# A change to a kernel

A Trainium2 kernel in raw Bass. Each change is traced through the code before it is run; then its result is given, and at the end why.

## The inputs

From the reference program:

~~~python
D_MODEL = 1024
BATCH = 1
SEQ = 256
DEPTH = 1
CONV_W = D_MODEL
CONV_K = 3
M_HEADS = 8
M_V = D_MODEL
M_DV = M_V // M_HEADS
M_DK = M_DV // 2
M_QK = M_HEADS * M_DK
QK_CONV_K = 4
CHUNK = 64
P_HEADS = 8
N_KEYS = 128
N_EXPERTS = N_KEYS * N_KEYS
P_TOPK = 16
P_DQ = 256
P_DKH = P_DQ // 2
P_BLOCK = 128
EPS = 1e-6
_IN_SIZES = (CONV_W, CONV_W, CONV_W, M_QK, M_QK, M_V, M_V, M_HEADS, M_HEADS, D_MODEL, D_MODEL)
IN_WIDTH = sum(_IN_SIZES)
SPLIT_IDX = tuple(int(s) for s in np.cumsum(_IN_SIZES)[:-1])
HEAD_DIM = 64
N_ATTN_HEADS = 8
ATTN_WIDTH = N_ATTN_HEADS * HEAD_DIM
LRU_WIDTH = D_MODEL - ATTN_WIDTH
N_LRU_BLOCKS = 8
LRU_BLOCK = LRU_WIDTH // N_LRU_BLOCKS
MIX_WIDTH = ATTN_WIDTH + LRU_WIDTH
IN_WIDTH_2 = 3 * ATTN_WIDTH + 2 * LRU_WIDTH
CONV_WIDTH = 4
LRU_C = 8.0
D_FF = 4 * D_MODEL
BLOCK_Q = 128
_drawn_inputs = setup_inputs
def setup_inputs(seed=0):
    out = dict(first_inputs(seed))
    for name, value in second_inputs(seed + 1).items():
        if name != "x":
            out[name + "_2"] = value
    return out
def setup_inputs(seed=0):
    import zlib
    import numpy as np
    out = dict(_drawn_inputs(seed))
    spreads = {}
    factors = {'norm1_pre': 2.814,
     'norm1_post': 3.609,
     'b_igate': 64.0,
     'mh_norm_w': 6.229,
     'norm2_post': 8.0,
     'norm1_g_2': 4.39,
     'conv_b_2': 6.39,
     'b_rg_2': 37.788,
     'b_ig_2': 31.492,
     'q_norm_g_2': 8.0,
     'k_norm_g_2': 8.0,
     'norm2_g_2': 9.342}
    for name, (base, spread) in spreads.items():
        noise = np.random.default_rng([zlib.crc32(name.encode()), seed]).standard_normal(out[name].shape)
        drawn = base * np.exp(spread * noise) if base else spread * noise
        out[name] = __import__('jax').numpy.asarray(drawn.astype(out[name].dtype))
    for name, factor in factors.items():
        out[name] = (out[name] * factor).astype(out[name].dtype)
    return out
~~~

## The kernel

This version passes the check below. Parts that the changes do not touch are left out, as marked.

~~~python
import numpy as np
import concourse.bass as bass
from concourse import mybir
from contextlib import ExitStack
f32 = mybir.dt.float32
bf16 = mybir.dt.bfloat16
f32r = mybir.dt.float32r
u32 = mybir.dt.uint32
ALU = mybir.AluOpType
AF = mybir.ActivationFunctionType
AX = mybir.AxisListType
EPS = 1e-6
NEG = -1.0e30
LOWEST = -3.4e38
T, D = 256, 1024
NS = 5
NB = 3
NG = 11
NGB = 8
H2 = [slice(0, 512), slice(512, 1024)]
class Own:
# ... lines 22 to 25 left out
    def inc(self, s=None, value=None):
        s = self.order if s is None else s
        self.counts[s.name] = self.counts.get(s.name, 0) + 1
        assert value is None or value == self.counts[s.name], (s.name, value, self.counts[s.name])
        self.now = (s, self.counts[s.name])
        return s, 1
# ... lines 32 to 35 left out
def plan_loads():
# ... lines 37 to 62 left out
    for nm, key, c0 in rest:
        plan(nm, key, 0, c0, 8, "cols")
# ... lines 65 to 81 left out
    at = {(name[0], 2 * name[1] + c): n for n, (name, i, c, kind) in enumerate(chunks)}
    behind = {chunks[at[place] + 2][1]: step for step, place in enumerate(ADA_AT)}
    moved, ordered = {}, []
    for i, load in enumerate(loads):
# ... lines 86 to 92 left out
def lay_out(inputs):
    packed = np.empty((len(LOADS), 128, 2048), np.float32)
    for i, (_, key, r0, c0, blocks, cols) in enumerate(LOADS):
# ... lines 96 to 99 left out
    rows_uv = np.concatenate([np.asarray(inputs["peer_u"][0]), np.asarray(inputs["peer_v"][0])], axis=1)
    return {"weights": packed, "w_if": np.ascontiguousarray(w_if), "peer_uv": rows_uv}
def build_program(nc, A, out):
    ctx = ExitStack()
    def sem(name):
        return ctx.enter_context(nc.semaphore(name))
    def sb(name, shape, dt=f32):
        return ctx.enter_context(nc.sbuf_tensor(name, shape, dt))
    loads, chunks = LOADS, CHUNKS
    load_at = {o[0]: i for i, o in enumerate(loads)}
    chunk_at = {}
    for n, (name, i, c, kind) in enumerate(chunks):
# ... lines 112 to 118 stand in the diff
        "x", "params0", "params1", "gate_bias", "w_if", "block_diag", "norm_bcast", "norms2", "out")]
    s_chunk, s_tr, s_ada0, s_adaR, s_gate, s_mlb, s_mlqk, s_mlo, s_score, s_comb, s_lgt, s_cum, s_val, s_lrug, s_first = [
        sem("s_" + n) for n in ("chunk", "transposed", "ada0_mm", "ada_mm", "gates_mm", "ml_bcast", "ml_qk", "ml_out",
                                "score_mm", "combine", "logits", "cums", "values", "lru_gates", "first_half")]
    (s_act, s_hi, s_fhi, s_nsq, s_nsd, s_cs, s_h, s_pad, s_silu, s_gx, s_v, s_mlw, s_hm, s_c, s_sig, s_sgm, s_sk, s_q,
     s_sct, s_ex, s_gelu, s_dg, s_lamx, s_v2, s_xl, s_rgt, s_w1, s_a2s, s_glg, s_relu, s_k0, s_xn) = [sem("s_" + n) for n in (
# ... lines 125 to 127 left out
    (s_vec, s_lov, s_flv, s_pc, s_acc, s_var, s_nrm, s_S1, s_hv, s_conv, s_gpre, s_gr, s_cols, s_mlW, s_mlS, s_den,
     s_accR, s_adab, s_u, s_ya, s_m1, s_mix, s_x1, s_y1, s_ei, s_dot, s_wgt, s_lamv, s_lam, s_qkt, s_xlc, s_qk2,
     s_idb, s_clip, s_spl, s_la, s_a2, s_lin, s_gl, s_lrum, s_gsq, s_xo, s_nmax, s_nbr, s_h2s, s_hu, s_rd, s_ei8) = [sem("s_" + n) for n in (
        "vec", "lo_vec", "feat_lo", "params", "ada0_acc", "var", "normed", "S1", "h_vec", "conv", "gate_pre",
        "gate_rows", "gate_cols", "ml_W", "ml_S", "den", "ada_acc", "ada_bc", "u", "ya", "m1", "mix", "x1", "y1n",
        "ei", "dot", "wgt", "lam_v", "lam", "qk_t", "xl_conv", "qkT2", "ident_b", "logit_clip", "softplus", "log_a",
        "a2", "lru_in", "gl", "lru_mul", "g_sq", "xo", "neg_max", "norm_bcast_read", "h2_done", "h_gained", "rstd_diag", "first_experts")]
    s_pool, s_flp, s_id, s_const, s_wbd, s_iu = [sem("s_" + n) for n in (
        "pool", "mix_lo", "ident", "consts", "wbd0", "iu")]
    def counted(*steps):
        at = {}
        for name, n in steps:
            for i in range(n):
                at[name, i] = len(at) + 1
        return at
    TR = counted(("p0", 1), ("x", 4), ("gates", 1), ("p1", 1), ("hm", 8), ("sk", 2), ("h2", 2), ("skb", 2), ("h2b", 2), ("h3", 4), ("qk2", 4),
                 ("h4", 4))
    FHI = counted(("h", 4), ("wif", 1), ("ya", 8), ("ym", 8), ("mix", 8), ("h2", 4), ("h3", 4), ("val_a", 4),
                  ("lru", 2), ("val_b", 4), ("h4", 4), ("g", 32))
    FLV = counted(("h", 4), ("h2", 4), ("h3", 4), ("val", 8), ("h4", 4))
    FLP = counted(("wif", 1), ("ya", 8), ("ym", 8), ("mix", 8), ("lru", 2), ("g", 32))
    NORM = counted(("x", 2), ("hm", 1), ("y1", 2), ("h2", 2), ("y2a", 1), ("h3a", 1), ("y2b", 1), ("h3b", 1), ("q2", 2),
                   ("k2", 2), ("h4", 2))
    SQ = counted(("x", 2), ("y1", 4), ("h2", 4), ("y2a", 2), ("h3a", 2), ("y2b", 2), ("h3b", 2), ("q2", 2), ("k2", 2),
                 ("h4", 4))
    NORM |= {(m, a): NORM[m + "ab"[a], 0] for m in ("y2", "h3") for a in range(2)}
    SQ |= {(m, 2 * a + j): SQ[m + "ab"[a], j] for m in ("y2", "h3") for a in range(2) for j in range(2)}
    TR |= {(m, 2 + i): TR[m + "b", i] for m in ("sk", "h2") for i in range(2)}
    for table in (TR, FHI, FLV):
        table |= {("h4", 2 * a + g): table["h4", 0] + 2 * g + a for g in (1, 0) for a in (1, 0)}
    FIRST = counted(("wo1", 1), ("q", 2), ("y2", 1), ("wp", 1))
# ... lines 159 to 176 stand in the diff
        return s_ring[SLOT[i]], 16 * SLOT[:i + 1].count(SLOT[i])
    ring = [sb(f"ring{i}", [128, 2048]) for i in range(NS)]
    whi = [sb(f"whi{i}", [128, 1024], f32r) for i in range(NB)]
    wlo = [sb(f"wlo{i}", [128, 1024], f32r) for i in range(NB)]
    xs = sb("xs", [128, 2, D])
    bc0 = sb("bc0", [128, D])
# ... lines 183 to 190 stand in the diff
    cs = sb("cs", [128, 8])
    sm = sb("sm", [128, 160])
    gb = sb("gb", [8, 2])
    tri = sb("tri", [128, 2, 128])
    warm = sb("warm", [128, 2])
    iota16 = sb("iota16", [128, 16])
    mneg = sb("mneg", [128, 128], bf16)
    identb = sb("identb", [128, 128], bf16)
    banks = [ctx.enter_context(nc.psum_tensor(f"bank{i}", [128, 512], f32)) for i in range(8)]
    stage = ExitStack()
    def st(name, shape, dt=f32):
        return stage.enter_context(nc.sbuf_tensor(name, shape, dt))
# ... lines 203 to 211 left out
    xn = st("xn", [128, 2, D])
    gates = st("gates", [8, 4, T])
    ones8 = st("ones8", [8, T])
    scr = st("scr", [128, 1664])
    accd = st("accd", [128, 2, 1024])
    nb = st("nb", [128, D])
# ... lines 218 to 223 stand in the diff
    hfh = feats.enter_context(nc.sbuf_tensor("hfh", [128, 8, T], f32r))
    hfl = feats.enter_context(nc.sbuf_tensor("hfl", [128, 8, T], f32r))
    h2t = st("h2t", [128, 2, D])
    qT = st("qT", [128, 2, T])
# ... lines 228 to 230 left out
    rx = st("rx", [128, 3, 40])
    pku = st("pku", [128, 64], u32)
    ei = st("ei", [128, 2, 128], u32)
# ... lines 234 to 239 stand in the diff
    mxl = st("mxl", [128, 8, T], f32r)
    qk_t = st("qk_t", [128, 2, 2, 512])
    v2 = st("v2", [128, 2, 512])
# ... lines 243 to 261 left out
    bc = [bc0[:, :], bcs[:, 1, :], bcs[:, 0, :], bcs[:, 2, :]]
# ... lines 263 to 281 left out
    P0 = [(0, rows(A["c"][0])), (8, rows(A["b_ada"][0])), (56, rows(A["norm1_pre"][0])),
          (64, A["conv_a_w"][0].rearrange("j (r p) -> (j r) p", p=128)),
          (88, A["conv_qk_w"][0].rearrange("j (r p) -> (j r) p", p=128))]
    P1 = [(0, rows(A["norm1_post"][0])), (8, rows(A["mh_norm_w"][0])), (16, rows(A["norm2_pre"][0])),
          (24, rows(A["norm2_post"][0])), (32, rows(A["norm1_g_2"][0])),
          (40, A["conv_w_2"][0].rearrange("j (r p) -> (j r) p", p=128)), (56, rows(A["conv_b_2"][0])),
          (60, rows(A["b_rg_2"][0])), (64, rows(A["b_ig_2"][0])), (68, rows(A["lru_lambda_2"][0])),
          (72, rows(A["norm2_g_2"][0]))]
# ... lines 290 to 300 stand in the diff
        if kind == "cols":
            v = s[:, :, 128 * c:128 * c + 128]
        elif kind == "rows":
            v = s[:, 2 * c:2 * c + 2, :]
        elif kind == "wide":
            v = s[:, :, 512 * c:512 * c + 512]
        else:
            v = s[:, c:c + 1, :]
        hi = whi[n % NB][:, :].rearrange("p (a b) -> p a b", a=v.shape[1])
        lo = wlo[n % NB][:, :].rearrange("p (a b) -> p a b", a=v.shape[1])
# ... lines 311 to 317 stand in the diff
        o = Own(s_chunk)
        frees = [()] * 8
        def bank(b):
# ... lines 321 to 323 left out
        def transposes(pb, srcs, n, *mark):
            for i, src in enumerate(srcs):
                r = e.transpose(pb[:, n * i:n * i + n], src, ident[0:src.shape[0], 0:src.shape[0]])
            r.then_inc(*o.inc(s_tr, TR[mark]))
        def split_done(n):
            e.wait_ge(s_hi, n + 1)
            e.wait_ge(s_lov, n + 1)
# ... lines 331 to 334 left out
        def product(name, f, b, xh, xl_, by_k=None):
# ... lines 336 to 343 left out
            e.wait_ge(s_lov, n + 1)
# ... lines 345 to 347 left out
        def part(n, k0, two, xh, xl_, start, stop, by_k=None, first=None, between=None):
# ... lines 349 to 356 left out
            def lows(a):
                e.wait_ge(s_lov, n + 1)
# ... lines 359 to 363 left out
            if first:
                lows(0).then_inc(*o.inc(s_first, first))
# ... lines 366 to 376 left out
        def scaled_features(a, src, pb, g, mark, shifted=False):
# ... lines 378 to 386 left out
        transposes(banks[7], [rows0[0:120, :]], 120, "p0", 0)
# ... lines 388 to 437 left out
        pb = bank(7)
# ... lines 439 to 447 left out
        transposes(bank(6), [rows1[0:82, :]], 82, "p1", 0)
# ... lines 449 to 476 left out
        def ada_sum(sec):
            e.wait_ge(s_accR, 4 * sec + 4)
            for half in range(2):
# ... lines 480 to 482 left out
                frees[6 + half] = ((s_adab, 2 * sec + half + 1),)
# ... lines 484 to 525 left out
        for f in range(8):
            product("wm", f, f % 4, yh, yl, None if f else ym_ready)
            frees[f % 4] = ((s_mix, f + 1),)
# ... lines 529 to 534 left out
        token_product("wo1", 0, 1, hh, hl, first=FIRST["wo1", 0])
        for i, b in enumerate((4, 5, 0, 1)):
# ... lines 537 to 539 left out
        def keys(g):
            transposes(bank(2 + g % 2), [slot(n_sk)[:, 4 * g + f, :] for f in range(4)], 128, "sk", g)
            frees[2 + g % 2] = ((s_sk, g + 1),)
        keys(0)
# ... lines 544 to 550 stand in the diff
            pb = bank(3)
            e.wait_ge(s_q, Q_DONE[h, 1])
            half_scores(h, 0, pb, 0)
            half_scores(h, 1, pb, 256).then_inc(*o.inc(s_score, SC_DONE[h, 1]))
            frees[3] = ((s_sct, SC_DONE[h, 1]),)
        def twice(v):
            return v.unsqueeze(1).to_broadcast([128, 2, 128])
        def query(g):
            product("wq", g, g % 3, hfh, hfl)
            frees[g % 3] = ((s_q, g + 3),)
        def shifts(two):
            e.wait_ge(s_adab, 4)
            for g in range(2):
                pb = bank(two[g])
                for i in range(4):
                    k = 4 * g + i
                    e.matmul(pb[:, 128 * i:128 * i + 128], bcs[:, 1, 128 * k:128 * k + 128], ident[:, :], start=i == 0,
                             stop=False, skip_group_check=True)
        def features(a, two):
            for g in range(2):
                e.wait_ge(s_hu, 2 * a + g + 1)
                e.wait_ge(s_rd, a + 1)
                scaled_features(a, h2t[:, a, :], banks[two[g]], g, "h2", True)
                frees[two[g]] = ((s_flv, FLV["h2", 2 * a + g]),)
        def first_scores(c, b):
            pb = bank(b)
            e.wait_ge(s_sk, 1)
            e.wait_ge(s_q, 1 + c)
            e.matmul(pb[:, 0:128], qT[:, c, 0:128], skT[:, c, :], start=True, stop=True).then_inc(*o.inc(s_score, 1 + c))
            frees[b] = ((s_sct, 1 + c),)
# ... lines 581 to 587 left out
        for c in range(2):
            hi, lo = split_done(WQ0 + c)
            q = bank(c)[:, 0:256].rearrange("p (r t) -> p r t", r=2)
            for k in range(8):
                e.wait_ge(s_fhi, FHI["h2", k // 4])
                e.wait_ge(s_flv, FLV["h2", k // 4])
# ... lines 594 to 599 left out
            r.then_inc(*o.inc(s_first, FIRST["q", c]))
            frees[c] = ((s_q, 1 + c),)
# ... lines 602 to 604 left out
        for f in range(2):
            e.wait_ge(s_fhi, FHI["h2", 3])
            e.wait_ge(s_flv, FLV["h2", 3])
            query(f)
        pb = bank(2)
        e.wait_ge(s_q, Q_DONE[0, 1])
        half_scores(0, 1, pb, 0).then_inc(*o.inc(s_score, SC_DONE[0, 1]))
        frees[2] = ((s_sct, SC_DONE[0, 1]),)
# ... lines 613 to 618 stand in the diff
                pb = bank(two[g])
                e.wait_ge(s_hu, 4 + 2 * a + g + 1)
                e.wait_ge(s_rd, 2 + a + 1)
                scaled_features(a, h2t[:, a, :], pb, g, "h3")
                frees[two[g]] = ((s_flv, FLV["h3", 2 * a + g]),)
        for n, (a, h) in enumerate(ITS):
            for k in range(16):
                i = 16 * n + k
                e.wait_ge(s_dg, i + 1)
                for j in range(2):
                    r = e.matmul(acc[a][j][:, :], dg[:, i % 4, :], expert_rows(i)[:, 1024 + 512 * j:1536 + 512 * j],
                                 start=h == 0 and k == 0, stop=h == 7 and k == 15)
# ... lines 631 to 641 stand in the diff
                frees[4 + 2 * a + j] = ((s_y1, 5 + 2 * a + j), (s_nsq, SQ["y2", 2 * a + j]))
        two = [bank(0), bank(1)]
        cs_ = []
        def q2_half(a, i0, i1):
            for g in range(2):
                e.wait_ge(s_fhi, FHI["h3", 2 * a + g])
                e.wait_ge(s_flv, FLV["h3", 2 * a + g])
# ... lines 649 to 693 left out
        def weights(g):
# ... lines 695 to 731 left out
        weights(0)
# ... lines 733 to 735 left out
        def tokens_columns(a, g):
            pb = bank(4 + 2 * a + g)
            e.wait_ge(s_hu, 8 + 2 * g + a + 1)
# ... lines 739 to 755 left out
        weights(1)
# ... lines 757 to 762 left out
        wp_part("wpx", 3, FIRST["wp", 0], lambda: tokens_columns(1, 0))
# ... lines 764 to 766 left out
        def up_rows(f, g):
# ... lines 768 to 776 left out
            e.wait_ge(s_lov, n + 1)
# ... lines 778 to 791 left out
        for g in range(32):
# ... lines 793 to 795 left out
            for a in range(2):
                l_h, l_l = gh[:, g, 128 * a:128 * a + 128], gl_[:, g, 128 * a:128 * a + 128]
                for c in range(2):
# ... lines 799 to 803 left out
                    if g == 31:
                        r.then_inc(*o.inc(s_comb, 257 + 2 * a + c))
            if g < 31:
                r.then_inc(*o.inc(s_chunk, chunk_at["dn", g] + 1))
    def scalar_program(e):
        o = Own(s_act)
        def hi(n):
            i, v, h, _ = chunk_of(n)
            e.wait_ge(*arrived(i))
            if n >= NB:
                e.wait_ge(s_chunk, n - NB + 1)
            e.activation(h, v, AF.Copy).then_inc(*o.inc(s_hi, n + 1))
# ... lines 816 to 820 left out
        def load_sqrt():
            e.wait_ge(s_id, 1)
            e.wait_ge(*o.now)
            e.activation(warm[:, 1:2], warm[:, 0:1], AF.Sqrt).then_inc(*o.inc())
# ... lines 825 to 833 left out
        def features_hi(a, g, pb, mark):
            e.wait_ge(s_tr, TR[mark, 2 * a + g])
            e.activation(hfh[:, 4 * g:4 * g + 4, 128 * a:128 * a + 128], pb[:, :].rearrange("p (k t) -> p k t", k=4),
                         AF.Copy).then_inc(*o.inc(s_fhi, FHI[mark, 2 * a + g]))
# ... lines 838 to 840 left out
        def ada_first(j):
# ... lines 842 to 844 left out
            for i in range(2):
                e.activation(accd[:, j % 2, 256 * i:256 * i + 256], slot(j)[:, i, :], AF.Copy, scale=cs[:, i:i + 1]).then_inc(
# ... lines 847 to 851 left out
        for a in range(2):
            e.activation(xn[:, a, :], xs[:, a, :], AF.Square, accum_out=sm[:, a:a + 1]).then_inc(
# ... lines 854 to 857 left out
        for a in range(2):
            e.wait_ge(s_nrm, a + 1)
            e.activation(xn[:, a, :], xs[:, a, :], AF.Copy, scale=sm[:, 2 + a:3 + a]).then_inc(*o.inc(s_xn, a + 1))
# ... lines 861 to 870 left out
        for g in range(4):
# ... lines 872 to 874 left out
            e.activation(hh[:, 2 * g:2 * g + 2, :], cg[:, 2 * g:2 * g + 2, :], AF.Copy).then_inc(
# ... lines 876 to 880 left out
        e.activation(yh[:, :, 0:16], wif[:, :, :], AF.Copy).then_inc(*o.inc(s_fhi, FHI["wif", 0]))
        for g in range(8):
            taken("qk"[g // 4], g % 4)
            e.activation(pad[:, g, 3:259], banks[g % 4][:, 0:256], AF.Copy).then_inc(*o.inc(s_pad, g + 1))
# ... lines 885 to 893 left out
        for j in range(2):
            for i in range(4):
                taken(f"v{j}", i)
            for a in range(2):
                e.activation(vx[:, a, 4 * j:4 * j + 4, 0:128], head_heads(banks[4 - 4 * j + a]), AF.Copy).then_inc(
# ... lines 899 to 905 left out
        def mlstm_out(h):
            e.wait_ge(s_den, h + 1)
            for a in range(2):
                r, num = dn[:, 8 * a + h:8 * a + h + 1], banks[6][:, 129 * a:129 * a + 128]
                e.activation(hm[:, 8 * a + h, :], num, AF.Copy, scale=r).then_inc(*o.inc())
# ... lines 911 to 913 left out
        for f in range(8):
# ... lines 915 to 917 left out
            e.activation(cg[:, f, :], banks[f % 4][:, 0:256], AF.Copy).then_inc(*o.inc(s_c, f + 1))
# ... lines 919 to 925 left out
        for g in range(8):
# ... lines 927 to 929 left out
            e.activation(yh[:, g, :], ya[:, g, :], AF.Copy).then_inc(*o.inc(s_fhi, FHI["ya", g]))
# ... lines 931 to 940 left out
        for h in range(8):
# ... lines 942 to 945 left out
            e.activation(yh[:, h, :], ya[:, h, :], AF.Copy).then_inc(*o.inc(s_fhi, FHI["ym", h]))
# ... lines 947 to 950 left out
        load_sqrt()
        for f in range(8):
            for m in ahead(chunk_at["wm", f]):
                hi(m)
            e.wait_ge(s_mix, f + 1)
            e.activation(hh[:, f, :], mix[:, f, :], AF.Copy).then_inc(*o.inc(s_fhi, FHI["mix", f]))
# ... lines 957 to 959 left out
        e.wait_ge(s_mix, 8)
        for a in range(2):
            square(h2t[:, a, H2[0]], banks[4 + a][:, :], ys[a][0], "y1", a)
# ... lines 963 to 965 left out
        def output_square(a):
            square(h2t[:, a, H2[1]], banks[a][:, :], ys[a][1], "y1", 2 + a)
            root(ys[a], "y1", a)
        def tokens_square(a):
            for j in range(2):
                e.wait_ge(s_x1, 2 * a + j + 1)
                square(jks[a][:, H2[j]], xs[:, a, H2[j]], hs[a][j], "h2", 2 * a + j)
        def keys(g):
            e.wait_ge(s_tr, TR["sk", g])
            e.activation(skT[:, 4 * g:4 * g + 4, :], banks[2 + g % 2][:, :].rearrange("p (a b) -> p a b", a=4),
                         AF.Copy).then_inc(*o.inc(s_sk, g + 1))
        def first_scores(c):
            e.wait_ge(s_score, c + 1)
            e.activation(sct[:, 0, c, :], banks[2 + c][:, 0:128], AF.Copy).then_inc(*o.inc(s_sct, c + 1))
        def first_query(a, c):
            s_ = slice(128 * a, 128 * a + 128)
            e.wait_ge(s_chunk, WQ0 + c + 1) if a else e.wait_ge(s_first, FIRST["q", c])
            e.activation(qT[:, c, s_], banks[c][:, s_], AF.Copy).then_inc(*o.inc(s_q, 2 * a + c + 1))
# ... lines 984 to 988 left out
        e.wait_ge(s_first, FIRST["wo1", 0])
        output_square(0)
        e.wait_ge(s_chunk, WQ0)
        output_square(1)
        tokens_square(0)
        root(hs[0], "h2", 0)
        keys(0)
        keys(1)
        hi(WQ0 + 2)
        for g in range(2):
            features_hi(0, g, banks[(6, 7)[g]], "h2")
# ... lines 1000 to 1003 left out
        root(hs[1], "h2", 1)
# ... lines 1005 to 1007 left out
        for g in range(2):
            features_hi(1, g, banks[(4, 5)[g]], "h2")
# ... lines 1010 to 1017 left out
        hi(WQ0 + 3)
        first_query(1, 1)
        e.wait_ge(s_score, SC_DONE[0, 1])
        e.activation(sct[:, 0, 2:4, :], banks[2][:, 0:256].rearrange("p (a b) -> p a b", a=2), AF.Copy).then_inc(
            *o.inc(s_sct, SC_DONE[0, 1]))
        def scores(h):
            if h >= 2:
                e.wait_ge(s_ei, 2 * h - 2)
            e.wait_ge(s_score, SC_DONE[h, 1])
            e.activation(sct[:, h % 2, :, :], banks[3][:, :].rearrange("p (a b) -> p a b", a=4), AF.Copy).then_inc(
# ... lines 1028 to 1035 stand in the diff
            if n >= 2 and c == 0:
                e.wait_ge(s_dg, 16 * n - 16)
            e.activation(za[:, n % 2, 16 + c:20 + c], za[:, n % 2, c:c + 4], AF.Gelu_apprx_tanh).then_inc(
                *o.inc(s_gelu, g + 1))
        def diagonal(i):
            if i % 4 == 0 or i > LAST:
                e.wait_ge(s_wgt, i // 4 + 1 if i < LAST else LAST // 4 + i - LAST + 1)
            if i >= 4:
                e.wait_ge(s_comb, i - 3)
            e.activation(dg[:, i % 4, :], ident[:, :], AF.Copy,
                         scale=za[:, i // 16 % 2, 16 + i % 16:17 + i % 16]).then_inc(*o.inc(s_dg, i + 1))
        def last_gelu(i):
            e.wait_ge(s_dot, i + 1)
            c = i - 240
            e.activation(za[:, 1, 16 + c:17 + c], za[:, 1, c:c + 1], AF.Gelu_apprx_tanh).then_inc(
                *o.inc(s_gelu, LAST // 4 + i - LAST + 1))
        def load_gelu():
            e.wait_ge(*o.now)
            e.activation(warm[:, 1:2], warm[:, 0:1], AF.Gelu_apprx_tanh).then_inc(*o.inc())
# ... lines 1055 to 1061 stand in the diff
            for j in range(2):
# ... lines 1063 to 1073 stand in the diff
                if g == LAST // 4:
                    break
                gelu(g)
                for i in range(4 * g, 4 * g + 4):
# ... lines 1078 to 1101 stand in the diff
        for g in range(2):
            features_hi(1, g, banks[2 + g], "h3")
        for m in range(3):
            hi(WQ0 + 19 + m)
        for wi, nm in enumerate(("q2", "k2")):
# ... lines 1107 to 1109 left out
            e.wait_ge(s_chunk, chunk_at[nm, 3] + 1)
            for a in range(2):
                if wi:
                    e.wait_ge(s_qkt, a + 1)
                e.activation(sqb[:, 512 * a:512 * a + 512], banks[2 * wi + a][:, :], AF.Square).then_inc(
                    *o.inc(s_nsq, SQ[nm, a]))
                sqrt(s8[:, 16 * wi + 8 * a:16 * wi + 8 * a + 8], nm, a)
        for i in range(4):
            taken("v2", i)
        for a in range(2):
            e.activation(v2[:, a, :], banks[6 + a][:, :], AF.Copy).then_inc(*o.inc(s_v2, a + 1))
        for f in range(4):
            taken("xl", f)
            e.activation(xlp[:, f, 3:259], banks[f % 2][:, 0:256], AF.Copy).then_inc(*o.inc(s_xl, f + 1))
# ... lines 1124 to 1143 left out
        def weights(g):
# ... lines 1145 to 1147 left out
        def values(g):
            for h in range(4 * g, 4 * g + 4):
                r0 = 64 * (h % 2)
                e.wait_ge(s_val, h + 1)
                e.activation(mxh[r0:r0 + 64, h // 2, :], banks[VAL_BANK[h]][r0:r0 + 64, 0:256], AF.Copy).then_inc(
# ... lines 1153 to 1157 left out
        weights(0)
# ... lines 1159 to 1164 left out
        for i in range(2):
            e.wait_ge(s_lrum, i + 1)
            e.activation(mxh[:, 4 + 2 * i:6 + 2 * i, :], tmp[:, 2 * i:2 * i + 2, :], AF.Copy).then_inc(
# ... lines 1168 to 1172 left out
        weights(1)
# ... lines 1174 to 1177 left out
        def tokens_square(j):
            for a in range(2):
                e.wait_ge(s_gsq, 2 * j + a + 1)
                square(sqb[:, 512 * a:512 * a + 512], xs[:, a, H2[j]], hs[a][j], "h4", 2 * j + a)
        tokens_square(0)
        for a in range(2):
            features_hi(a, 0, banks[4 + 2 * a], "h4")
        hi(chunk_at["up", 0] + 1)
        for a in range(2):
            features_hi(a, 1, banks[5 + 2 * a], "h4")
        tokens_square(1)
        for g in range(32):
# ... lines 1190 to 1194 left out
            e.activation(gh[:, g, :], rl[:, g % 3, :], AF.Copy).then_inc(*o.inc(s_fhi, FHI["g", g]))
# ... lines 1196 to 1198 left out
    def vector_program(e):
        o = Own(s_vec)
        def lo(n):
            _, v, h, l = chunk_of(n)
            e.wait_ge(s_hi, n + 1)
            e.tensor_tensor(l, v, h.bitcast(f32), ALU.subtract).then_inc(*o.inc(s_lov, n + 1))
# ... lines 1205 to 1209 left out
        def var(r, ssq, count, *mark):
            e.tensor_scalar(r, ssq, 1.0 / count, EPS, ALU.mult, ALU.add).then_inc(*o.inc(s_var, NORM[mark]))
# ... lines 1212 to 1221 left out
        def gained(out, src, gain, s):
            e.tensor_tensor(out, src, gain, ALU.mult).then_inc(*o.inc(s))
        def add_normed(a, j, z):
            e.scalar_tensor_tensor(out=xs[:, a, H2[j]], in0=z, scalar=ys[a][2], in1=xs[:, a, H2[j]], op0=ALU.mult,
# ... lines 1226 to 1228 left out
        def features_lo(a, g, pb, mark):
            s_ = (slice(None), slice(4 * g, 4 * g + 4), slice(128 * a, 128 * a + 128))
            e.wait_ge(s_fhi, FHI[mark, 2 * a + g])
            e.tensor_tensor(hfl[s_], pb[:, :].rearrange("p (k t) -> p k t", k=4), hfh[s_].bitcast(f32),
                            ALU.subtract).then_inc(*o.inc(s_flv, FLV[mark, 2 * a + g]))
# ... lines 1234 to 1247 left out
        def ada_sum(sec):
            for half in range(2):
# ... lines 1250 to 1253 left out
                if sec == 2:
                    e.scalar_tensor_tensor(out=dst, in0=banks[6 + half][:, :], scalar=1.0, in1=dst, op0=ALU.add,
                                           op1=ALU.add).then_inc(*o.inc(s_adab, m))
                else:
                    e.tensor_tensor(dst, banks[6 + half][:, :], dst, ALU.add).then_inc(*o.inc(s_adab, m))
            if sec != 1:
                e.wait_ge(s_adab, m)
# ... lines 1261 to 1461 left out
        for f in range(8):
# ... lines 1463 to 1466 left out
            e.tensor_tensor(mix[:, f, :], mix[:, f, :], m1[:, f, :], ALU.add).then_inc(*o.inc(s_mix, f + 1))
# ... lines 1468 to 1484 left out
        def output_norm(a):
# ... lines 1486 to 1488 left out
            for j in range(2):
                add_normed(a, j, jks[a][:, H2[j]])
        def tokens_norm(a):
            e.wait_ge(*o.now)
            gained(h2t[:, a, H2[0]], xs[:, a, H2[0]], bcs[:, 0, H2[0]], s_hu)
            root_bias(hs[a], "h2", a, SQ["h2", 2 * a])
            gained(h2t[:, a, H2[1]], xs[:, a, H2[1]], bcs[:, 0, H2[1]], s_hu)
        def tokens_scale(a):
            rstd(hs[a], "h2", a)
            diagonal(a)
        def tokens_done(a):
            for j in range(2):
                e.wait_ge(s_tr, TR["h2", 2 * a + j])
                e.scalar_tensor_tensor(out=h2t[:, a, H2[j]], in0=h2t[:, a, H2[j]], scalar=hs[a][2], in1=bcs[:, 1, H2[j]],
                                       op0=ALU.mult, op1=ALU.add).then_inc(*o.inc(s_h2s))
# ... lines 1504 to 1506 left out
        for g in range(2):
            features_lo(0, g, banks[(6, 7)[g]], "h2")
        output_norm(1)
        tokens_norm(1)
        def route(n):
            a, h = ITS[n]
# ... lines 1513 to 1519 left out
            e.wait_ge(s_sct, SC_DONE[h, a] if n else 1)
            e.wait_ge(*o.now)
            for c in range(2):
                if c and n == 0:
                    e.wait_ge(s_sct, 2)
# ... lines 1525 to 1546 left out
            def decode(k0, k1):
# ... lines 1548 to 1564 left out
                r = e.scalar_tensor_tensor(out=ei[:, a, 16 * h + k0:16 * h + k1], in0=e12[:, k0:k1], scalar=128.0,
# ... lines 1566 to 1584 left out
        def dot(i):
            n, row = i // 16, expert_rows(i)[:, 0:1024]
            if i % 16 == 0:
                e.wait_ge(s_wgt, 4 * n - 4) if n >= 2 else e.wait_ge(s_h2s, 2 * n + 2)
            e.wait_ge(*landed(i))
            e.tensor_tensor_reduce(row, row, h2t[:, ITS[n][0], :], 1.0, 0.0, ALU.mult, ALU.add,
# ... lines 1591 to 1601 left out
        def last_weight(i):
            c = i - 240
            av = za[:, 1, 16 + c:17 + c]
            e.wait_ge(s_gelu, LAST // 4 + i - LAST + 1)
            e.scalar_tensor_tensor(out=av, in0=av, scalar=rx[:, 0, 33:34], in1=rx[:, 0, 16 + c:17 + c], op0=ALU.mult,
                                   op1=ALU.mult).then_inc(*o.inc(s_wgt, LAST // 4 + i - LAST + 1))
        def experts_norm(a):
            for j in range(2):
                e.wait_ge(s_nsq, SQ["y2", 2 * a + j])
                e.wait_ge(*o.now)
                gained(h2t[:, a, H2[j]], banks[4 + 2 * a + j][:, :], bcs[:, 2, H2[j]], s_y1)
                if j == 0:
                    root_bias(ys[a], "y2", a, SQ["y2", 2 * a])
            z = o.now
            yield
            rstd(ys[a], "y2", a)
            e.wait_ge(*z)
            for j in range(2):
# ... lines 1620 to 1630 stand in the diff
            yield
            for g in range(2):
                features_lo(a, g, banks[2 * a + g], "h3")
        def lru_rate():
# ... lines 1635 to 1648 left out
            e.wait_ge(*o.now)
            e.tensor_tensor(l3, l3, l0, ALU.add).then_inc(*o.inc())
            e.wait_ge(*o.now)
            e.tensor_scalar(l3, l3, -8.0, None, ALU.mult).then_inc(*o.inc(s_lam, 1))
# ... lines 1653 to 1663 stand in the diff
            dot(i)
            for _ in range(ROUTE_AT[i]):
# ... lines 1666 to 1674 stand in the diff
            if i == 233:
# ... lines 1676 to 1684 stand in the diff
        for m in range(3):
            lo(WQ0 + 19 + m)
        for wi, nm in enumerate(("q2", "k2")):
            if wi:
                for i in range(4):
                    lo(chunk_at["k2", i] + 2)
            for a in range(2):
                sl = s8[:, 16 * wi + 8 * a:16 * wi + 8 * a + 8]
                e.wait_ge(s_nsq, SQ[nm, a])
# ... lines 1694 to 1696 left out
                var(sl, sl, 64.0, nm, a)
# ... lines 1698 to 1787 left out
        def tokens_done(j):
            for a in range(2):
                if j and a == 0:
                    e.wait_ge(s_first, FIRST["wp", 0])
                else:
                    e.wait_ge(s_chunk, chunk_at["wpx", 2 + j] + 1)
                e.tensor_tensor(xs[:, a, H2[j]], xs[:, a, H2[j]], banks[2 * j + a][:, :], ALU.add).then_inc(
                    *o.inc(s_gsq, 2 * j + a + 1))
                e.wait_ge(*o.now)
                gained(xn3[:, a, H2[j]], xs[:, a, H2[j]], bcs[:, 1, H2[j]], s_hu)
        tokens_done(0)
        lo(chunk_at["up", 0])
        for a in range(2):
            features_lo(a, 0, banks[4 + 2 * a], "h4")
        lo(chunk_at["up", 0] + 1)
        tokens_done(1)
        for a in range(2):
            features_lo(a, 1, banks[5 + 2 * a], "h4")
# ... lines 1806 to 1829 left out
        for a in range(2):
            for c in range(2):
                xo = xs[:, a, 512 * c:512 * c + 512]
                e.wait_ge(s_comb, 257 + 2 * a + c)
                e.scalar_tensor_tensor(out=xo, in0=banks[4 + 2 * a + c][:, :], scalar=hs[a][2], in1=xo, op0=ALU.mult,
                                       op1=ALU.add).then_inc(*o.inc(s_xo, 2 * a + c + 1))
    def gpsimd_program(e):
# ... lines 1837 to 1861 left out
        e.dma_start(wif[:, :, :], A["w_if"]).then_inc(s_if, 16)
        e.dma_start(gb[:, 0:1], A["b_igate"].rearrange("a h -> h a")).then_inc(s_gbias, 16)
        e.dma_start(gb[:, 1:2], A["b_fgate"].rearrange("a h -> h a")).then_inc(s_gbias, 16)
        for r0, src in P1:
            e.dma_start(rows1[r0:r0 + src.shape[0], :], src).then_inc(s_p1, 16)
        for i, nm in enumerate(("q_norm_g_2", "k_norm_g_2")):
            for j in range(2):
                e.dma_start(rows1[80 + i:81 + i, 64 * j:64 * j + 64], A[nm]).then_inc(s_p1, 16)
        e.wait_ge(s_S1, 1)
        for j, c in enumerate((2, 3, 4, 5)):
            e.dma_start(bc[j], A["b_ada"][0][1024 * c:1024 * c + 1024].partition_broadcast(128)).then_inc(s_bc[j], 16)
        e.dma_start(nb[:, :], A["norm1_post"][0].partition_broadcast(128)).then_inc(s_nb, 16)
        for j, nm in enumerate(("norm2_pre", "norm2_post")):
            e.wait_ge(s_nbr, 1 + j)
            e.dma_start(nb[:, :], A[nm][0].partition_broadcast(128)).then_inc(s_nb, 16)
# ... lines 1877 to 1891 stand in the diff
        e.memset(wbd[:, :, :], 0.0).then_inc(*o.inc(s_wbd, 1))
        e.wait_ge(s_wbd, 1)
        for i, nm in enumerate(("w_rg_2", "w_ig_2")):
            for c in range(2):
                src = A[nm][0].rearrange("(m o) c d -> o c m d", o=2)[c]
                e.dma_start(wbd[64 * c:64 * c + 64, 4 * i:4 * i + 4, 64 * c:64 * c + 64], src).then_inc(s_bd, 16)
        e.memset(xlp[:, :, 0:3], 0.0).then_inc(*o.inc(s_wbd, 2))
    def sync_program(e):
        last_chunk = {i: n for n, (_, i, _, _) in enumerate(chunks)}
        def released(i):
            name = loads[i][0]
            if name[0] == "adc":
                j = name[1]
                e.wait_ge(s_ada0, name[1] + 1)
            elif name[0] == "ada":
                e.wait_ge(s_accR, 4 * name[1] + name[2] + 1)
            elif name[0] == "sk":
                e.wait_ge(s_tr, TR["sk", 3])
            else:
                e.wait_ge(s_lov, last_chunk[i] + 1)
        for r0, src in P0:
            e.dma_start(rows0[r0:r0 + src.shape[0], :], src).then_inc(s_p0, 16)
        for i in range(8):
            e.dma_start(places[i], A["weights"][i]).then_inc(s_ring[i], 16)
            if i == 1:
# ... lines 1917 to 1931 stand in the diff
                e.dma_start(out[0][128 * a:128 * a + 128, 512 * c:512 * c + 512],
                            xs[:, a, 512 * c:512 * c + 512]).then_inc(s_out, 16)
        e.wait_ge(s_out, 64)
# ... lines 1935 to 1941 left out
_INS = ["x", "c", "b_ada", "norm1_pre", "norm1_post", "conv_a_w", "conv_qk_w", "b_igate", "b_fgate", "mh_norm_w",
        "norm2_pre", "norm2_post", "norm1_g_2", "conv_w_2", "conv_b_2", "w_rg_2", "b_rg_2", "w_ig_2",
        "b_ig_2", "lru_lambda_2", "q_norm_g_2", "k_norm_g_2", "norm2_g_2"]
# ... lines 1945 to 1957 left out
~~~

## The check

Each version is built for the chip and then run in the instruction-level simulator with its race detector on. The run must end, and the outputs must be finite and agree with the reference within bounds. A version can fail by a data race, a semaphore race, a deadlock, NaN or inf, wrong values, a read of memory that it has not written, or a refusal by the build. The simulator fills memory that was never written with NaN and refuses most reads of bytes that still belong to an earlier tile. The race detector takes semaphore waits and drains, with what follows from them, as order. Queue order serves between TensorE's matmuls and transposes, except in the row-tile case below; on another engine it does not order a compute instruction's write after an earlier compute instruction's read, whatever the distance. It also counts as data races, when nothing orders them, two engines on one PSUM bank and 32-partition quadrant, reads included; two matmuls from different row tiles of one tiling mode into one bank and quadrant; and two Pool instructions in which different Q7 cores both read or both write the same 16 partitions, the cores being counted from each operand's start partition. A wait on an engine's compute instruction covers its earlier compute instructions. Most reads of SBUF or PSUM bytes last written under another tensor's name are refused, padding included.

## Change 1, to the kernel above

~~~diff
--- before.py
+++ after.py
@@ -112,7 +112,7 @@
         chunk_at[(name[0], 2 * name[1] + c)] = n
     WQ0 = chunk_at["wq", 0]
     NCH = len(chunks)
-    s_ring = [sem(f"s_ring{i}") for i in range(NS)] + [sem(f"s_early{i}") for i in range(3)]
+    s_ring = [sem(f"s_ring{i}") for i in range(NS)] + [sem(f"s_early{i}") for i in range(7)]
     s_gath = [sem(f"s_gather{i}") for i in range(NG)]
     s_bc = [sem(f"s_bc{i}") for i in range(4)]
     s_x, s_p0, s_p1, s_gbias, s_if, s_bd, s_nb, s_n2, s_out = [sem("s_" + n) for n in (
@@ -159,18 +159,24 @@
     W1 = counted(("exp", 1), ("ln", 1), ("w", 4), ("exp1", 1), ("ln1", 1), ("w1", 4))
     W1 |= {("exp", 1): W1["exp1", 0], ("ln", 1): W1["ln1", 0]} | {("w", 4 + h): W1["w1", h] for h in range(4)}
     VAL_BANK = [2, 3, 2, 3, 4, 5, 6, 7]
-    ROUTE_AT = [2 if 4 <= i < 16 else int(i >= 16 and i % 16 < 12 and i // 16 + 2 < 16) for i in range(256)]
-    EXP_AFTER = {1: 1, 3: 2} | {4 * n + 1: n + 2 for n in range(1, 14)}
+    ROUTE_AT = [0 if i < 4 else 2 if i < 10 else int(i < 22 or i % 16 >= 6 or i % 16 < 2) for i in range(226)] + [0] * 30
+    EXP_AFTER = {2: 1, 4: 2} | {4 * n + 3: n + 2 for n in range(1, 14)}
+    QUERY_AT = {3: (6, 7), 7: (8,), 11: (9,)} | {16 * n + 3: (8 + n,) for n in range(2, 6)} | {131: (14,), 147: (15,)}
+    SCORE_AT = {16 * n + 7: (n + 3) // 2 for n in range(1, 10, 2)} | {16 * 10 + 7: 7}
+    ROUND = (0, 1, 2, 3, 9, 4, 5, 6, 7, 10, 8)
+    ROW_SLOT = [i if i < 9 else ROUND[(i - 9) % NG] for i in range(256)]
+    ROW_BEFORE = [max((j for j in range(i) if ROW_SLOT[j] == ROW_SLOT[i]), default=None) for i in range(256)]
     def landed(i):
-        return s_gath[i % NG], 16 * (i // NG + 1)
+        return s_gath[ROW_SLOT[i]], 16 * ROW_SLOT[:i + 1].count(ROW_SLOT[i])
     Q_DONE = {(0, 0): 2, (0, 1): 4} | {(h, a): 2 * h + 4 for h in range(1, 8) for a in range(2)}
     SC_DONE = {(0, 0): 2, (0, 1): 3} | {(h, a): h + 3 for h in range(1, 8) for a in range(2)}
-    LAST = 244
-    NORM_AT = (244, 245, 246, 248, 251)
+    LAST = 248
+    NORM_AT = (229, 231, 233, 235, 241)
     I_WQ, I_Q2 = load_at["wq", 0], load_at["q2", 0]
     A0, A1 = I_WQ % NS, (I_WQ + 1) % NS
     UV_SLOTS = [(I_WQ + 2 + j) % NS for j in range(3)]
-    SLOT = [i if i < 8 else i % NS if i < I_WQ else (A0, A1)[(i - I_WQ) % 2] if i < I_Q2 else (I_WQ + i - I_Q2) % NS
+    WQ_SLOT = (A0, 8, 9, 10, 11, A1, A0, A1)
+    SLOT = [i if i < 8 else i % NS if i < I_WQ else WQ_SLOT[i - I_WQ] if i < I_Q2 else (I_WQ + i - I_Q2) % NS
             for i in range(len(loads))]
     BEFORE = [max((j for j in range(i) if SLOT[j] == SLOT[i]), default=None) for i in range(len(loads))]
     def arrived(i):
@@ -183,8 +189,6 @@
     bcs = sb("bcs", [128, 3, D])
     ident = sb("ident", [128, 128])
     masks = sb("masks", [128, 384])
-    rows0 = sb("rows0", [128, 128])
-    rows1 = sb("rows1", [128, 128])
     pc0 = sb("pc0", [128, 120])
     pc1 = sb("pc1", [128, 82])
     ada = sb("ada", [128, 16])
@@ -218,6 +222,8 @@
     sgt = st("sgt", [128, 2, T])
     wif = st("wif", [128, 8, 16])
     sel = st("sel", [8, 8, 128])
+    rows0 = st("rows0", [128, 128])
+    rows1 = st("rows1", [128, 128])
     ones_f = st("ones_f", [128, 128])
     stage.close()
     feats = ExitStack()
@@ -234,6 +240,7 @@
     za = st("za", [128, 2, 32])
     dg = st("dg", [128, 4, 128])
     gbuf = st("gbuf", [128, NGB, 2048])
+    g3 = st("g3", [128, D])
     stage.close()
     xn3 = feats.enter_context(nc.sbuf_tensor("xn3", [128, 2, D], f32))
     mxh = st("mxh", [128, 8, T], f32r)
@@ -290,11 +297,15 @@
     G = [gates[:, i, :] for i in range(4)]
     ADA_PE = (7, 7, 7, 7, 7, 7, 6, 6)
     places = [r[:, :] for r in ring] + [t[:, :, :].rearrange("p a b -> p (a b)") for t in (ya, qkT, cg)]
+    places += [gbuf[:, j, :] for j in range(4, 8)]
+    row_places = [gbuf[:, j, :] for j in range(4)] + [ring[j][:, :] for j in UV_SLOTS] + [gbuf[:, j, :] for j in range(4, 8)]
+    qTs = [q.rearrange("p (c t) -> p c t", c=2) for q in (bc0[:, 0:512], bc0[:, 512:1024], bcs[:, 0, 0:512], bcs[:, 0, 512:1024],
+                                                         bcs[:, 1, 0:512])]
+    qTs = [qT] + qTs[0:4] + [qT, qTs[4], qT]
     def slot(i):
         return places[SLOT[i]].rearrange("p (k c) -> p k c", k=loads[i][4])
     def expert_rows(i):
-        j = i % NG
-        return gbuf[:, j, :] if j < NGB else ring[UV_SLOTS[j - NGB]][:, :]
+        return row_places[ROW_SLOT[i]]
     def chunk_of(n):
         name, i, c, kind = chunks[n]
         s = slot(i)
@@ -311,7 +322,7 @@
         return i, v, hi, lo
     def ahead(n):
         return [n + 2] if 0 < n < WQ0 or WQ0 + 16 <= n < NCH - 2 else []
-    ITS = [(n % 2, n // 2) for n in range(16)]
+    ITS = [(n % 2, n // 2) for n in range(12)] + [(0, 6), (0, 7), (1, 6), (1, 7)]
     def head_heads(pb):
         return pb[:, :].rearrange("p (h c) -> p h c", h=4)
     def tensor_program(e):
@@ -544,7 +555,7 @@
         keys(1)
         def half_scores(h, a, pb, at):
             for c in range(2):
-                r = e.matmul(pb[:, at + 128 * c:at + 128 * c + 128], qT[:, c, 128 * a:128 * a + 128],
+                r = e.matmul(pb[:, at + 128 * c:at + 128 * c + 128], qTs[h][:, c, 128 * a:128 * a + 128],
                              skT[:, 2 * h + c, :], start=True, stop=True)
             return r
         def scores(h):
@@ -613,6 +624,8 @@
         query(2)
         query(3)
         scores(1)
+        query(4)
+        query(5)
         acc = [[bank(4 + 2 * a + j) for j in range(2)] for a in range(2)]
         def block_features(a, two):
             for g in range(2):
@@ -631,11 +644,11 @@
                     if i == 255 and j == 0:
                         r.then_inc(*o.inc(s_first, FIRST["y2", 0]))
                 r.then_inc(*o.inc(s_comb, i + 1))
-                if k == 3 and n < 12:
-                    query(4 + n)
-                if k == 7 and n < 12 and n % 2:
-                    scores(2 + n // 2)
-                if i == 248:
+                for g in QUERY_AT.get(i, ()):
+                    query(g)
+                if i in SCORE_AT:
+                    scores(SCORE_AT[i])
+                if i == 235:
                     block_features(0, (0, 1))
         for a in range(2):
             for j in range(2):
@@ -1028,8 +1041,13 @@
                 *o.inc(s_sct, SC_DONE[h, 1]))
         def query(g):
             e.wait_ge(s_chunk, WQ0 + g + 1)
-            e.wait_ge(s_score, SC_DONE[g // 2 - 1, 1])
-            e.activation(qT[:, g % 2, :], banks[g % 3][:, 0:256], AF.Copy).then_inc(*o.inc(s_q, g + 3))
+            if g // 2 in (5, 7):
+                e.wait_ge(s_score, SC_DONE[{5: 0, 7: 5}[g // 2], 1])
+            elif g // 2 == 6:
+                e.wait_ge(s_h2s, 4)
+            else:
+                e.wait_ge(s_hu, 4)
+            e.activation(qTs[g // 2][:, g % 2, :], banks[g % 3][:, 0:256], AF.Copy).then_inc(*o.inc(s_q, g + 3))
         def gelu(g):
             n, c = g // 4, 4 * (g % 4)
             e.wait_ge(s_dot, 4 * g + 4)
@@ -1055,7 +1073,7 @@
         def experts_square(a):
             e.wait_ge(s_ei, 16)
             for j in range(2):
-                e.wait_ge(s_comb, 240) if a == 0 else e.wait_ge(s_first, FIRST["y2", 0]) if j == 0 else e.wait_ge(s_comb, 256)
+                e.wait_ge(s_comb, 224) if a == 0 else e.wait_ge(s_first, FIRST["y2", 0]) if j == 0 else e.wait_ge(s_comb, 256)
                 square(junks[j], banks[4 + 2 * a + j][:, :], ys[a][j], "y2", 2 * a + j)
             root(ys[a], "y2", a)
         def block_square(a):
@@ -1063,11 +1081,16 @@
                 e.wait_ge(s_x1, 4 + 2 * a + j + 1)
                 square(junks[j], xs[:, a, H2[j]], hs[a][j], "h3", 2 * a + j)
             root(hs[a], "h3", a)
+        hi(WQ0 + 4)
         query(2)
+        hi(WQ0 + 5)
         query(3)
+        hi(WQ0 + 6)
         scores(1)
         for n in range(16):
-            if n < 15:
+            if 1 <= n < 7:
+                hi(WQ0 + 9 + n)
+            elif 12 <= n < 15:
                 hi(WQ0 + 4 + n)
             for q in range(4):
                 g = 4 * n + q
@@ -1078,24 +1101,26 @@
                     diagonal(i)
                 if g in EXP_AFTER:
                     route_exp(EXP_AFTER[g])
-                if q == 1 and n < 12:
-                    query(4 + n)
-                if q == 2 and n < 12 and n % 2:
-                    scores(2 + n // 2)
-                if g == 60:
+                if g == 0:
+                    for c in (4, 5):
+                        query(c)
+                        hi(WQ0 + c + 3)
+                for c in QUERY_AT.get(4 * g + 3, ()):
+                    query(c)
+                    if c == 6:
+                        hi(WQ0 + 9)
+                if 4 * g + 3 in SCORE_AT:
+                    scores(SCORE_AT[4 * g + 3])
+                if g in (56, 57):
                     load_sqrt()
-                    experts_square(0)
+                    experts_square(0) if g == 56 else block_square(0)
                     load_gelu()
+                if g == 59:
+                    for f in range(2):
+                        features_hi(0, f, banks[f], "h3")
         for i in range(LAST, 256):
             last_gelu(i)
             diagonal(i)
-            if i == 244:
-                load_sqrt()
-                block_square(0)
-                load_gelu()
-            if i == 249:
-                for g in range(2):
-                    features_hi(0, g, banks[g], "h3")
         load_sqrt()
         experts_square(1)
         block_square(1)
@@ -1620,11 +1645,11 @@
                 add_normed(a, j, h2t[:, a, H2[j]])
             x = o.now
             yield
-            e.wait_ge(s_n2, 32)
+            e.wait_ge(s_n2, 16)
             e.wait_ge(*x)
-            gained(h2t[:, a, H2[0]], xs[:, a, H2[0]], bcs[:, 0, H2[0]], s_hu)
+            gained(h2t[:, a, H2[0]], xs[:, a, H2[0]], g3[:, H2[0]], s_hu)
             root_bias(hs[a], "h3", a, SQ["h3", 2 * a])
-            gained(h2t[:, a, H2[1]], xs[:, a, H2[1]], bcs[:, 0, H2[1]], s_hu)
+            gained(h2t[:, a, H2[1]], xs[:, a, H2[1]], g3[:, H2[1]], s_hu)
             yield
             rstd(hs[a], "h3", a)
             diagonal(a)
@@ -1653,11 +1678,12 @@
         for i, _ in enumerate(route(0)):
             if i == 1:
                 tokens_scale(1)
-        lo(WQ0 + 2)
-        for g in range(2):
-            features_lo(1, g, banks[(4, 5)[g]], "h2")
-        for a in range(2):
-            tokens_done(a)
+            if i == 9:
+                for g in range(2):
+                    features_lo(1, g, banks[(4, 5)[g]], "h2")
+                lo(WQ0 + 2)
+        lo(WQ0 + 3)
+        tokens_done(0)
         norm0 = experts_norm(0)
         rt, n_rt = route(1), 1
         for i in range(256):
@@ -1666,9 +1692,13 @@
                 if next(rt, rt) is rt and n_rt < 15:
                     n_rt += 1
                     rt = route(n_rt)
-            if i == 1:
-                lo(WQ0 + 3)
-            if i % 16 == 4 and i < 240:
+            if i in (1, 3, 4, 6, 8, 10):
+                lo(WQ0 + {1: 4, 3: 5, 4: 6, 6: 7, 8: 8, 10: 9}[i])
+            if i == 9:
+                tokens_done(1)
+            if i % 16 == 4 and 1 <= i // 16 < 7:
+                lo(WQ0 + 9 + i // 16)
+            elif i % 16 == 4 and 12 <= i // 16 < 15:
                 lo(WQ0 + 4 + i // 16)
             if i < LAST and i % 4 == 3:
                 weight(i // 4)
@@ -1676,9 +1706,7 @@
                 lru_rate()
             if i in NORM_AT:
                 next(norm0, None)
-            if LAST < i <= 252:
-                last_weight(i - 1)
-            if i >= 252:
+            if i >= LAST:
                 last_weight(i)
         for _ in experts_norm(1):
             pass
@@ -1877,15 +1905,17 @@
         for i in range(256):
             n = i // 16
             e.wait_ge(s_ei8, 1) if i < 8 else e.wait_ge(s_ei, n + 1)
-            if i >= NG:
-                e.wait_ge(s_comb, i - NG + 1)
-            elif i == NGB:
+            if ROW_BEFORE[i] is not None:
+                e.wait_ge(s_comb, ROW_BEFORE[i] + 1)
+            elif ROW_SLOT[i] == 4:
                 e.wait_ge(s_tr, TR["sk", 3])
+            elif ROW_SLOT[i] >= 7:
+                e.wait_ge(s_lov, WQ0 + 2 * (ROW_SLOT[i] - 6) + 2)
             a, h = ITS[n]
             at = 16 * h + i % 16
             e.indirect_dma_start(
                 out=expert_rows(i), out_offset=None, in_=A["peer_uv"],
-                in_offset=bass.IndirectOffsetOnAxis(ap=ei[:, a, at:at + 1], axis=0)).then_inc(s_gath[i % NG], 16)
+                in_offset=bass.IndirectOffsetOnAxis(ap=ei[:, a, at:at + 1], axis=0)).then_inc(s_gath[ROW_SLOT[i]], 16)
         e.wait_ge(s_comb, 256)
         e.wait_ge(s_flv, FLV["h3", 3])
         e.wait_ge(s_fhi, FHI["h3", 3])
@@ -1917,15 +1947,20 @@
                 for a in range(2):
                     e.dma_start(xs[:, a, :], A["x"][0][128 * a:128 * a + 128, :]).then_inc(s_x, 16)
         for i in range(8, len(loads)):
-            if i == I_WQ + 2:
-                e.wait_ge(s_h2s, 4)
-                for j, nm in enumerate(("norm1_g_2", "norm2_g_2")):
-                    e.dma_start(bcs[:, j, :], A[nm][0].partition_broadcast(128)).then_inc(s_n2, 16)
-            released(BEFORE[i])
+            if i == I_WQ + 5:
+                e.dma_start(g3[:, :], A["norm1_g_2"][0].partition_broadcast(128)).then_inc(s_n2, 16)
+            if i == I_Q2 + 5:
+                e.wait_ge(s_sct, SC_DONE[6, 1])
+                e.dma_start(bcs[:, 1, :], A["norm2_g_2"][0].partition_broadcast(128)).then_inc(s_n2, 16)
+            if BEFORE[i] is not None:
+                released(BEFORE[i])
+            else:
+                e.wait_ge(s_mix, 8)
+                e.wait_ge(s_adab, 8)
             if I_Q2 + 2 <= i < I_Q2 + 5:
-                last = max(r for r in range(256) if r % NG == NGB + UV_SLOTS.index(SLOT[i]))
+                last = max(r for r in range(256) if ROW_SLOT[r] == 4 + UV_SLOTS.index(SLOT[i]))
                 e.wait_ge(s_comb, last + 1)
-            e.dma_start(ring[SLOT[i]][:, :], A["weights"][i]).then_inc(s_ring[SLOT[i]], 16)
+            e.dma_start(places[SLOT[i]], A["weights"][i]).then_inc(s_ring[SLOT[i]], 16)
         for a in range(2):
             for c in range(2):
                 e.wait_ge(s_xo, 2 * a + c + 1)
~~~

### Trace

1. Hunks in order.
- `s_ring` gains four semaphores (12 in all).
- The schedule tables change: `ROUTE_AT`, `EXP_AFTER`, `QUERY_AT`, `SCORE_AT`, `ROUND`, `ROW_SLOT`, `ROW_BEFORE`, `LAST` 248, `NORM_AT`, `WQ_SLOT`.
- `rows0` and `rows1` move into the first stage, and `g3` [128, 1024] joins the second.
- `places` gains `gbuf` 4 to 7. `row_places` reorders the gather slots. `qTs` puts heads 1 to 4 and 6 into `bc0` and `bcs`.
- `ITS` ends (0,6),(0,7),(1,6),(1,7).
- Tensor: queries 4 and 5 are early, the rest are by table, and `block_features` moves to i = 235.
- Scalar: query waits, hi positions and squares at g = 56 and 57 change.
- Vector: the `s_n2` wait goes from 32 to 16, `g3` is read, and the lo positions and `tokens_done` move.
- Pool: waits per slot. Sync: the norm loads are split and the weight loads go to `places`.

2. Route steps. The old table gives 24 + 13·12 = 180 steps, twelve per route. The new one gives 12 (i = 4..9), 12 (10..21) and 13 windows of 12 from 22..33 to 214..225, again 180. From n = 2 on, route n ends at i = 16(n−1)+5 for n = 2 (i = 21) and at 16(n−1)+1 for n = 3 (i = 33). Route 15 ends at 225. The count closes.

3. Can `scores` starve or overwrite a route? `SCORE_AT` is 23:2, 55:3, 87:4, 119:5, 151:6, 167:7. The scalar waits `s_ei >= 2*h-2`. Head 7 needs 12, and route 11 ends at i = 161. Head 2 needs 2, and route 1 ends at 9. Route 12, (0,6), starts at 166 after score 151, and route 13, (0,7), starts at 182 after 167. Routes 14 and 15 reuse both `sct` halves, which nothing overwrites. Closed.

4. Chunk buffers, NB = 3. `hi(WQ0+9+n)` for n = 1..6 gives chunks 10..15. Chunk 10 waits for query 7 (after row 3), chunk 13 for query 10 (row 35), and chunk 15 for query 12 (row 67). Query 10 at row 35 has its lo at vector i = 20, and query 15 at 147 has lo at i = 100. Start: query 7 after row 3 needs lo(7) at vector i = 6, while the scalar is blocked in g = 0. The next scalar result the vector needs is gelu 1, for weight 1 at i = 7, which comes after lo(7). Query 8 needs lo(8) at i = 8, before weight 2 at i = 11. No cycle.

5. Query storage. Heads 1 to 4 wait `s_hu` 4, the last read of `bcs[:, 0]` by `tokens_norm(1)`. The `output_norm` calls are earlier on that queue. Head 5 reuses `qT` after score value 3 (head 0), and head 7 after value 8 (head 5). Head 6 takes `bcs[:, 1, 0:512]` after `s_h2s` 4, the last `tokens_done` read. The tensor `shifts` reads precede chunk 12. Each view is 512 fp32 split (2, 256), the shape of `qT`. Closed.

6. Gather slots. Rows 0..8 take slots 0..8, row 9 slot 0, row 13 slot 9, row 18 slot 10. Slot 7 is `gbuf` 4, which held load I_WQ+1, chunks 2 and 3. Its wait is `s_lov` WQ0+4, which is chunk 3's lo. Slots 8, 9, 10 wait WQ0+6, +8, +10, also right. Later uses wait `s_comb` of `ROW_BEFORE`. `landed` counts per slot. Closed.

7. Weight loads. `WQ_SLOT` loads 1 to 4 have no `BEFORE` and wait `s_mix` 8 and `s_adab` 8. Does `gbuf` 4..7 cover a first-stage tensor still in use, such as `mix`, which the scalar copies after `s_mix`? Lines 203 to 211 and 228 to 230 are left out, so the addresses cannot be formed. Load 7 waits the lo of chunk 11 (i = 36) and is needed by hi(14) at n = 5. I_Q2 waits chunk 13's lo at i = 68 and is needed at n = 12. Closed apart from the unseen addresses.

8. Tail. a = 0 ends at row 223, so `s_comb` 224 fits. At g = 56 the scalar root needs the norm segment at vector i = 229, before weight 57 at 231. At g = 57 it needs the segments at 231 (after weight 57) and 233, before weight 58 at 235. `block_features` after row 235 needs the segment at 235, and `features_hi` at g = 59 precedes the segment at 241. Rows 224 on use only a = 1, so `h2t[:, 0]` is free. `LAST` = 248: gelu and weight counts run 62, then 63 to 70, and diagonal 248 waits 63. No cycle in the printed lines. `lru_rate` and `route_exp` have bodies left out.

9. The norm vectors. Before, both DMAs were started together after `s_h2s` 4, each adding 16 to `s_n2`. The vector's `e.wait_ge(s_n2, 32)` in `experts_norm` thus covered `bcs[:, 0]` and `bcs[:, 1]`. Now the first fills `g3` at I_WQ+5, and the wait of 16 at i = 233 covers it. The second DMA, into `bcs[:, 1, :]`, is started at I_Q2+5. Before it, loads I_Q2+2 to I_Q2+4 wait `s_comb` of the last row of each UV slot. Row 255 is ROUND[246 % 11 = 4], slot 9; row 254 is slot 3; rows 256−11.. give slots 4, 5 and 6 at rows 245, 246 and 247. So the second DMA starts after row 247, later than the vector's first wait of 16. That keeps the wait of 16 unambiguous. `experts_norm(1)` repeats 16, already met.

10. Who waits for the second DMA? The reader is `gained(xn3[:, a, H2[j]], xs[:, a, H2[j]], bcs[:, 1, H2[j]], s_hu)` in the last `tokens_done`. Its waits are `s_first` or `s_chunk` for `wpx`, and `o.now`. None is raised by that DMA. The loads that feed `wpx` follow the DMA on the sync queue, but the Trainium skill page on DMA says completion is not FIFO per issuing engine, and that only the completion semaphore at its full count shows that the data has landed. The diff adds no wait of 32, and the only printed one has become 16. Lines 1698 to 1787 are left out and could hold a second one. In the old code it would have been redundant, since the same vector queue had already waited 32.

11. Is the DMA's write side ordered? It waits `s_sct` 9, which follows head 6's scores, hence query 12 and 13's writes and the `s_h2s` 4 read. The write side is sound; only the read side is open.

12. Weighing. The slot, chunk, route and tail schedules close where visible. The printed access that loses its printed wait for its own DMA's full count in the diff is the vector read of `bcs[:, 1]` against the `norm2_g_2` DMA. On usual timing the data would have landed, so the values could be right, but the race detector may report it. Second is the possible overlap of the early `gbuf` loads with first-stage tensors, also a data race. The forecast is a data race on `bcs[:, 1, :]`, with doubt left for a wait in the unseen lines.

Verdict before the run: it fails with a data race (chance of passing: 36 in 100).

### Result

The version passed the check. It also gave the right result on a Trainium2 chip.

## Why change 1 passed

A near version deadlocked:

~~~text
DeadlockException: Deadlock detected!
simulate(): machine quiescent with 54 timeline(s) still parked — deadlock:
  core 0 I-10375: parked on SemWait { wait: SyncWait { sync_type: semaphore, id: 171, ant_name: Some("s_gelu"), wait_mode: sem_ge_imm, wait_value: Some(26), wait_reg: None }, receive_overhead_ns: 7 }
  core 0 I-12389: parked on SemWait { wait: SyncWait { sync_type: semaphore, id: 145, ant_name: Some("s_combine"), wait_mode: sem_ge_imm, wait_value: Some(101), wait_reg: None }, receive_overhead_ns: 8 }
[cut]
~~~

From that version to this one:

~~~diff
--- before.py
+++ after.py
@@ -162,5 +162,5 @@
     ROUTE_AT = [0 if i < 4 else 2 if i < 10 else int(i < 22 or i % 16 >= 6 or i % 16 < 2) for i in range(226)] + [0] * 30
     EXP_AFTER = {2: 1, 4: 2} | {4 * n + 3: n + 2 for n in range(1, 14)}
-    QUERY_AT = {3: (6, 7), 7: (8,), 11: (9,)} | {16 * n + 3: (8 + n,) for n in range(2, 8)}
+    QUERY_AT = {3: (6, 7), 7: (8,), 11: (9,)} | {16 * n + 3: (8 + n,) for n in range(2, 6)} | {131: (14,), 147: (15,)}
     SCORE_AT = {16 * n + 7: (n + 3) // 2 for n in range(1, 10, 2)} | {16 * 10 + 7: 7}
     ROUND = (0, 1, 2, 3, 9, 4, 5, 6, 7, 10, 8)
~~~

The fragile place is head 7's query. It goes into `qT`, which head 5 still holds. The scalar branch therefore waits `e.wait_ge(s_score, SC_DONE[{5: 0, 7: 5}[g // 2], 1])`, which for queries 14 and 15 is `SC_DONE[5, 1]` = 8. The tensor engine raises 8 in `scores(5)`, placed by `SCORE_AT` at row 16·7+7 = 119. The scalar wait must therefore stand after the diagonals up to row 119. `{131: (14,), 147: (15,)}` does that: 119 < 131.

The near version put query 14 at 16·6+3 = 99. The scalar queue, at g = 24, waited for score 8. The tensor engine could not reach row 119, because the diagonals from row 100 on stand behind that wait. `gelu(25)`, which raises `s_gelu` to 26, stands behind it too. The message shows exactly a wait for `s_gelu` 26, and one for `s_combine` 101, which is row 100's product. The rule comes from the code: each engine meets its waits in program order, so a wait must not precede work that its producer needs.

The feared read of `bcs[:, 1]` was not reported. Since the race detector was on, it took the read as ordered, by a wait or by what follows from one.

The trace in hindsight. Step 10 turned the absence of a printed `s_n2` wait of 32 into the forecast. It admitted that a second wait could exist, then ranked the race first on the argument that such a wait would formerly have been redundant. A missing wait on that DMA's semaphore does not show that the read is unordered. The pass contradicts the forecast.

Step 5 found the reuse of `qT` ("head 7 after value 8 (head 5)") and closed it as a question of overwriting only. It never asked whether the scalar queue can reach value 8. Step 4 stopped its cycle check at the early queries and the chunk buffers, and step 8's "No cycle in the printed lines" rested on the tail. Setting `QUERY_AT` (131, 147) beside `SCORE_AT` (head 5 at 119) would have shown that this wait is satisfiable, and that neither query's copy may be placed before row 119. The slot and row counts of steps 2, 3, 6 and 9 recount correctly.

To carry over. When a buffer is reused by a later query whose copy waits on an earlier head's scores, compare the row at which the copy is placed with the row at which those scores are issued, because the waiting queue also feeds the rows between.
